# A change to a kernel

A Trainium2 kernel in raw Bass. Each change is traced through the code before it is run; then its result is given, and at the end why.

## The inputs

From the reference program:

~~~python
D_MODEL = 1024
BATCH = 1
SEQ = 256
DEPTH = 2
CHUNK = 64
Q_BLOCK = 128
D_SSM = 512
SSM_GROUP = 16
N_GROUPS = D_SSM // SSM_GROUP
STATE = 64
N_HEADS = 8
HEAD_DIM = 64
D_ATTN = N_HEADS * HEAD_DIM
IDX_HEADS = 8
IDX_DIM = 32
TOPK_MAX = 256
IDX_SCALE = (IDX_HEADS ** -0.5) * (IDX_DIM ** -0.5)
ATTN_SCALE = HEAD_DIM ** -0.5
N_BUCKETS = 32
MAX_DIST = 128
D_FF = 2816
N_BRANCH = 2
IN_SIZES = (D_SSM, D_ATTN, D_ATTN, D_ATTN, IDX_HEADS * IDX_DIM, IDX_DIM, IDX_HEADS, D_MODEL, D_MODEL)
D_IN = sum(IN_SIZES)
ALPHA = (2 * DEPTH) ** 0.25
BETA = (8 * DEPTH) ** -0.25
LN_EPS = 1e-5
kernel_name = "hybrid_s5_dsa_macaron_deepnorm"
_drawn_inputs = setup_inputs
def setup_inputs(seed: int = 0) -> dict:
    key = jax.random.key(seed)
    ks = jax.random.split(key, 24)
    nrm = lambda k, shape, scale: jax.random.normal(k, shape, jnp.float32) * scale
    L_ = DEPTH
    lam_im0 = jnp.pi * jnp.arange(STATE, dtype=jnp.float32)
    return {
        "x": nrm(ks[0], (BATCH, SEQ, D_MODEL), 1.0),
        "ffn1_w_up": nrm(ks[1], (L_, D_MODEL, 2 * D_FF), D_MODEL ** -0.5),
        "ffn1_w_down": nrm(ks[2], (L_, D_FF, D_MODEL), BETA * D_FF ** -0.5),
        "ln1_g": 1.0 + nrm(ks[3], (L_, D_MODEL), 0.02),
        "ln1_b": nrm(ks[4], (L_, D_MODEL), 0.02),
        "w_in": nrm(ks[5], (L_, D_MODEL, D_IN), D_MODEL ** -0.5),
        "ssm_lam_re": -0.5 + nrm(ks[6], (L_, N_GROUPS, STATE), 0.01),
        "ssm_lam_im": lam_im0 + nrm(ks[7], (L_, N_GROUPS, STATE), 0.01),
        "ssm_log_dt": jax.random.uniform(ks[8], (L_, N_GROUPS), jnp.float32,
                                         math.log(1e-3), math.log(1e-1)),
        "ssm_b_re": nrm(ks[9], (L_, N_GROUPS, STATE, SSM_GROUP), (2 * SSM_GROUP) ** -0.5),
        "ssm_b_im": nrm(ks[10], (L_, N_GROUPS, STATE, SSM_GROUP), (2 * SSM_GROUP) ** -0.5),
        "ssm_c_re": nrm(ks[11], (L_, N_GROUPS, SSM_GROUP, STATE), STATE ** -0.5),
        "ssm_c_im": nrm(ks[12], (L_, N_GROUPS, SSM_GROUP, STATE), STATE ** -0.5),
        "ssm_d": nrm(ks[13], (L_, D_SSM), 1.0),
        "ssm_w_glu": nrm(ks[14], (L_, D_SSM, D_SSM), D_SSM ** -0.5),
        "w_branch": nrm(ks[15], (L_, N_BRANCH, D_SSM, D_MODEL), BETA * D_SSM ** -0.5),
        "w_out": nrm(ks[16], (L_, D_MODEL, D_MODEL), BETA * D_MODEL ** -0.5),
        "ln2_g": 1.0 + nrm(ks[17], (L_, D_MODEL), 0.02),
        "ln2_b": nrm(ks[18], (L_, D_MODEL), 0.02),
        "ffn2_w_up": nrm(ks[19], (L_, D_MODEL, 2 * D_FF), D_MODEL ** -0.5),
        "ffn2_w_down": nrm(ks[20], (L_, D_FF, D_MODEL), BETA * D_FF ** -0.5),
        "ln3_g": 1.0 + nrm(ks[21], (L_, D_MODEL), 0.02),
        "ln3_b": nrm(ks[22], (L_, D_MODEL), 0.02),
        "rel_bias": nrm(ks[23], (N_BUCKETS, N_HEADS), 0.5),
    }
def setup_inputs(seed=0):
    import zlib
    import numpy as np
    out = dict(_drawn_inputs(seed))
    spreads = {}
    factors = {'ssm_lam_re': 64.0,
     'ssm_lam_im': 64.0,
     'ssm_log_dt': 64.0,
     'ssm_b_re': 64.0,
     'ssm_b_im': 64.0,
     'ssm_c_re': 64.0,
     'ssm_c_im': 64.0,
     'ssm_w_glu': 3.725,
     'rel_bias': 4.518}
    for name, (base, spread) in spreads.items():
        noise = np.random.default_rng([zlib.crc32(name.encode()), seed]).standard_normal(out[name].shape)
        drawn = base * np.exp(spread * noise) if base else spread * noise
        out[name] = __import__('jax').numpy.asarray(drawn.astype(out[name].dtype))
    for name, factor in factors.items():
        out[name] = (out[name] * factor).astype(out[name].dtype)
    return out
~~~

## The kernel

This version passes the check below. Parts that the changes do not touch are left out, as marked.

~~~python
import math
from contextlib import ExitStack
import concourse.bass as bass
from concourse import mybir
F32 = mybir.dt.float32
F32R = mybir.dt.float32r
BF16 = mybir.dt.bfloat16
ALU = mybir.AluOpType
ACT = mybir.ActivationFunctionType
P = 128
SEQ = 256
D = 1024
DEPTH = 2
D_FF = 2816
# ... lines 15 to 32 left out
NT = SEQ // P
KT = D // P
CW = 256
NC_UP = D_FF // CW
HK = D_FF // P
NJ = N_GROUPS // 2
NQ = D_SSM // P
HALF = SEQ // 2
QW = 1024
RAW = 4
RING = 8
UP_Q = 4 * NC_UP
# ... lines 45 to 51 left out
OUT_Q = KT
MIX_Q = PROJ_Q + 2 * BRANCH_Q + GLU_Q + OUT_Q
MIX0 = FFN_Q
FFN2_0 = MIX0 + MIX_Q
LAYER_Q = FFN2_0 + FFN_Q
GLU0 = MIX0 + PROJ_Q
BRA0 = GLU0 + GLU_Q
BRS0 = BRA0 + BRANCH_Q
# ... lines 60 to 65 stand in the diff
IDX_AT = [(2, 1, 1), (2, 1, 3), (3, 0, 2)]
OUT_AT = [(5, 1, 1), (6, 0, 1), (7, 1, 1), (8, 0, 1)]
ATT_C = 6
SCORES_AT, TRANSPOSE_AT, VALUES_AT = 3, 7, 8
LAST_VALUES_AT = 22
# ... lines 71 to 80 left out
KEYS = [P, SEQ]
# ... lines 82 to 86 left out
def build(nc, A, out):
    sem = nc.alloc_semaphore
    def sb(name, shape, dt=F32):
        return nc.alloc_sbuf_tensor(name, shape, dt)
    raw = sb("raw", [P, RAW, QW])
    ring_at = (nc.sbuf_base + 31) // 32 * 32
# ... lines 93 to 100 stand in the diff
    y_hl = nc.alloc_sbuf_tensor_at("y_hl", [P, 2, NQ, SEQ], F32R, offset=tab_at)
    ys_hl = nc.alloc_sbuf_tensor_at("ys_hl", [P, 2, NQ, SEQ], F32R, offset=tab_at + 4 * NJ * HALF)
    y_h, y_l, ys_h, ys_l = y_hl[:, 0], y_hl[:, 1], ys_hl[:, 0], ys_hl[:, 1]
    b_t = sb("b_t", [P, 4, NQ, P])
    c_t = sb("c_t", [P, 4, NJ, 32])
    k0_t = sb("k0_t", [P, NQ, P])
    ident = sb("ident", [P, P])
    ident_bf = sb("ident_bf", [P, P], BF16)
    cst = sb("cst", [P, 16])
    spare = sb("spare", [P, 4])
    started = sb("started", [P, 3])
    stats = sb("stats", [P, NT, 2, 6])
    end_stats = sb("end_stats", [P, 4, 6])
    mean_var = sb("mean_var", [P, NT, 2])
    var_eps = sb("var_eps", [P, NT, 1])
    rstd = sb("rstd", [P, NT, 1])
# ... lines 117 to 126 left out
    at = [arena]
# ... lines 128 to 135 left out
    hh = place("hh", [P, HK, SEQ], F32R)
    hl_at = at[0]
    hl = place("hl", [P, HK, SEQ], F32R)
    x_cols = nc.alloc_sbuf_tensor_at("x_cols", [P, NT, 2, 512], F32, offset=hl_at + 4 * SEQ * (HK - KT))
    silu = place("silu", [P, NT, CW])
# ... lines 141 to 147 left out
    at[0] = affine_at
    bias_sb = place("bias_sb", [N_HEADS, 2 * SEQ])
    bias_tab = place("bias_tab", [N_HEADS, N_BUCKETS])
    at[0] = arena
# ... lines 152 to 157 left out
    at[0] = qk_at
# ... lines 159 to 164 left out
    at[0] = stg_at
    affine_mix = place("affine_mix", [P, 2, D])
    at[0] = stg_at
# ... lines 168 to 172 left out
    at[0] = relu_at
    prob = place("prob", [P, 2, 3 * P])
    prob_t = place("prob_t", [P, 2, 3, P])
    ssm_at = at[0]
# ... lines 177 to 179 left out
    at[0] = ssm_at
    glu = place("glu", [P, NQ, SEQ])
    ps = nc.alloc_psum_tensor("ps", [P, 8, 512], F32)
    bias_rows = nc.dram_tensor("bias_rows", (N_HEADS, 512), F32, kind="Internal").ap()
    raw_landed = [sem(f"raw_landed{i}") for i in range(RAW)]
    xt_landed = [sem(f"xt_landed{i}") for i in range(2 * NT)]
    x_landed = [sem(f"x_landed{i}") for i in range(NT)]
    g_landed = [sem(f"g_landed{i}") for i in range(2)]
    S = {}
# ... lines 189 to 203 stand in the diff
    def tok(i):
        return slice(i * P, (i + 1) * P)
    def f32(ap):
        return ap.bitcast(F32)
    def used(s):
        return START + s
    def first(l):
        return l * LAYER_Q
    def mix(l, s):
        return l * LAYER_Q + s
    def width(s):
        r = s % LAYER_Q
        return 2 * PROJ[(r - MIX0) // 4][2] if MIX0 <= r < GLU0 else QW
# ... lines 217 to 234 stand in the diff
        else:
            eng.wait_ge(S["pe_used"], used(tile(l, c) + 4))
    def wait_acc(eng, n, s_end, t, half):
        if t == 1 and half == 1:
            eng.wait_ge(S["pe_used"], used(s_end))
        else:
            eng.wait_ge(S["acc_done"], 3 * n + 2 * t + half + 1)
    def xt_part(stage, i, half):
        return part(stage, i, half) - 2 * NT
    def x_cols_half(i, half):
        return x_cols[:, i, half, :].rearrange("p (k n) -> p k n", n=P)
    def xt_half(i, half):
        return ps[:, XT[i] + half, :].rearrange("p (k n) -> p k n", n=P)
# ... lines 248 to 256 left out
    with block:
        @block.sync
        def _(sp):
            def load(passed, s, pairs):
                if s >= RAW:
                    sp.wait_ge(S["split_done"], used(s - RAW + 1) + passed)
# ... lines 263 to 266 left out
            def up_chunk(l, i, s, w, c, tiles=range(4)):
                for q in tiles:
                    dst = raw[:, (s + q) % RAW, :].rearrange("p (t g n) -> p t g n", t=2, g=2)
                    load(RING * i, s + q, [(dst[:, :, g], w[l, :, 2 * q:2 * q + 2, g, c, :]) for g in range(2)])
# ... lines 271 to 283 left out
            def ffn(l, which, n, s0):
                w_up = A[f"ffn{which}_w_up"].rearrange("l (t p) (g c n) -> l p t g c n", p=P, g=2, c=NC_UP)
                w_dn = A[f"ffn{which}_w_down"].rearrange("l (k p) (h n) -> l k p h n", p=P, h=2)
                for c in range(PEEL):
                    if n == 0 and c == 0:
# ... lines 289 to 294 left out
                        sp.dma_start(ident[:, :], A["ident"]).then_inc(S["ident_landed"], 16)
# ... lines 296 to 345 left out
        def _(act):
            def split_hi(i, s):
                w = width(s)
                act.wait_ge(raw_landed[s % RAW], 32 * (2 * i + s // RAW + 1))
                if s >= RING:
                    act.wait_ge(S["pe_used"], used(s - RING + 1) + RING * i)
                nc.scalar.copy(whi[:, s % RING, 0:w], raw[:, s % RAW, 0:w]).then_inc(S["hi_done"], 1)
            def splits(s, n=4):
                for q in range(n):
                    split_hi(0, s + q)
            def x_hi(t, i, halves=range(2)):
                for half in halves:
# ... lines 358 to 379 stand in the diff
            def prepare_b(l, q):
                act.wait_ge(S["bt_done"], NQ * l + q + 1)
                nc.scalar.copy(b_t[:, :, q, :], ps[:, 0, :].rearrange("p (v n) -> p v n", v=4)
                               ).then_inc(S["bt_ready"], 1)
            def transition(stage, s, l=None):
                splits(s, 4)
                x_hi(stage, 0)
                splits(s + 4, 4)
                if l is not None:
# ... lines 389 to 405 stand in the diff
                    prepare_b(prep, NQ - 1)
            def proj_read(l, c, t):
                wait_proj(act, l, c, t)
                name, col, w = PROJ[c]
                src = ps[:, proj_bank(c, t), :]
                ins = None
                if name == "u":
                    ins = nc.scalar.copy(stg[:, c % 2, t, :], src)
                elif name == "idx":
                    nh = IDX_HEADS * IDX_DIM
                    nc.scalar.copy(stg[:, c % 2, t, 0:nh], src[:, 0:nh])
                    nc.scalar.copy(stg[:, c % 2, t, nh:nh + P].rearrange("p (r n) -> p r n", r=4),
# ... lines 418 to 447 left out
            def bu_copy(l, half):
                act.wait_ge(S["bu_done"], 2 * l + half + 1)
                for q in (2 * half, 2 * half + 1):
                    at = (q % 2) * SEQ
                    src = ps[:, BU:BU + 4, at:at + SEQ].rearrange("p r (v n) -> p v r n", v=2)
                    nc.scalar.copy(turned_in(q), src).then_inc(S["bu_read"], 1)
            def relu_read(l, n):
# ... lines 455 to 461 left out
                for hd in heads:
                    at = hd // 4 * P if n == 0 else 0
# ... lines 464 to 506 left out
            def ya_hi(l, p):
                act.wait_ge(S["pv_done"], N_PAIRS * l + p + 1)
                nc.scalar.copy(ya_h[:, p, :], ps[:, PV, 0:SEQ]).then_inc(S["yah_done"], 1)
            def load_table(func):
                nc.scalar.activation(started[:, 2:3], started[:, 0:1], func)
            def mixer(l):
# ... lines 513 to 540 left out
                def gelu(g):
# ... lines 542 to 546 left out
                    nc.scalar.copy(y_h[:, cols, :], u_t[:, cols, :]).then_inc(S["yh_done"], 1)
# ... lines 548 to 574 left out
                for g in range(2):
                    if g == 0:
                        act.wait_ge(S["gm_done"], l + 1)
                    else:
                        act.wait_ge(S["pe_used"], used(mix(l, GLU0 + GLU_Q)))
# ... lines 580 to 588 left out
                def m_hi(t):
                    act.wait_ge(S["mt_done"], NT * l + t + 1)
                    nc.scalar.mul(xh[:, :, tok(t)], merged_view(t), 0.5).then_inc(S["mh_done"], 1)
# ... lines 592 to 603 left out
            nc.scalar.copy(whi[:, 0, 0:512], raw[:, 0, 0:512]).then_inc(S["first_hi"], 1)
            act.wait_ge(raw_landed[0], 32)
            nc.scalar.copy(whi[:, 0, 512:1024], raw[:, 0, 512:1024]).then_inc(S["hi_done"], 1)
# ... lines 607 to 612 left out
            for l in range(DEPTH):
# ... lines 614 to 618 left out
                if following is not None:
                    transition(3 * following, first(following))
        @block.tensor
        def _(pe):
# ... lines 623 to 626 left out
            def w(ring, s, a, b):
                return ring[:, s % RING, a:b]
            def wait_split(s, i=0):
                pe.wait_ge(S["split_done"], used(s + 1) + RING * i)
            def x_transpose(stage, i, halves=range(2)):
                for half in halves:
                    pe.wait_ge(S["tok_ready"], ready(stage, i, half))
                    for k in range(4 * half, 4 * half + 4):
# ... lines 635 to 655 stand in the diff
                        k = 2 * q + kk
                        a, b2 = kk * 512, kk * 512 + 512
                        ins = split_mm(ps[:, 2 * b + t, :], xh[:, k, tok(t)], xl[:, k, tok(t)],
                                       w(whi, s + q, a, b2), w(wlo, s + q, a, b2), k == 0, k == KT - 1)
                    if t == 1:
                        ins.then_inc(S["pe_used"], 1)
                    if q == 1 and between is not None:
# ... lines 663 to 671 stand in the diff
                    return nc.tensor.matmul(ps[:, t, :], a[:, k, tok(t)], w(ring, q, at, at + 512),
                                            start=start, stop=stop)
                pe.wait_ge(S["xh_done"], part(0, 0, 0))
                pe.wait_ge(S["first_hi"], 1)
                product(xh, whi, 0, 0, 0, start=True)
                pe.wait_ge(S["x_ready"], part(0, 0, 0))
                product(xl, whi, 0, 0, 0)
                pe.wait_ge(S["first_lo"], 1)
                product(xh, wlo, 0, 0, 0)
                pe.wait_ge(S["hi_done"], 1)
                product(xh, whi, 0, 1, 0)
                product(xl, whi, 0, 1, 0)
                wait_split(0)
                product(xh, wlo, 0, 1, 0)
# ... lines 686 to 692 left out
                ins.then_inc(S["pe_used"], 1)
                for q in range(1, 4):
                    for t in range(NT):
# ... lines 696 to 698 left out
                        for k in (2 * q, 2 * q + 1):
                            for a in (xh, xl):
                                product(a, whi, q, k, t)
                        if t == 0:
                            wait_split(q)
                        for k in (2 * q, 2 * q + 1):
                            ins = product(xh, wlo, q, k, t, stop=k == KT - 1)
                        if t == 1:
                            ins.then_inc(S["pe_used"], 1)
# ... lines 708 to 722 stand in the diff
                                   w(whi, s, n * 512, n * 512 + 512), w(wlo, s, n * 512, n * 512 + 512),
                                   k == 0, k == last)
                return ins
            def last_tiles(s, k0, n, t, ah, al):
                for half in range(2):
                    cols = slice(half * 512, half * 512 + 512)
                    for k in range(k0, n):
                        if t == 0 and half == 0:
                            wait_split(s + k)
                        ins = split_mm(ps[:, ACC[t] + half, :], ah[:, k, tok(t)], al[:, k, tok(t)],
                                       whi[:, (s + k) % RING, cols], wlo[:, (s + k) % RING, cols], k == 0, k == n - 1)
                        if t == 1 and half == 1:
                            ins.then_inc(S["pe_used"], 1)
                    if t == 0 or half == 0:
                        ins.then_inc(S["acc_done"], 1)
            def late_pass(f, s, k0, n, ah, al, stage, prep):
                for k in range(k0, n - LAST_K):
                    if k % 2 == 0:
                        pe.wait_ge(S["h_split"], steps(f, k // 2) + 1)
                    wait_split(s + k)
                    wide_k(s + k, k, 0, ah, al, ACC[0], n - 1)
                if prep is not None:
                    prepare_quarter(prep, f, NQ - 1)
                pe.wait_ge(S["h_split"], steps(f, NC_UP - 1) + 1)
                last_tiles(s, n - LAST_K, n, 0, ah, al)
                for k in range(k0, n - (END_K if stage is None else LAST_K)):
# ... lines 749 to 754 stand in the diff
                    end_tiles(s, n - END_K, n, ah, al)
            def end_tiles(s, k0, n, ah, al):
                def piece(bank, a, b, tiles, start=False):
                    at = a % 512 if bank else 0
                    for k in tiles:
                        ins = split_mm(ps[:, bank, at:at + b - a], ah[:, k, tok(1)], al[:, k, tok(1)],
                                       whi[:, (s + k) % RING, a:b], wlo[:, (s + k) % RING, a:b],
                                       start and k == tiles[0], k == n - 1)
                        if bank == 0 or b - a == 512 and k >= n - END_K and k < n - LAST_K and a == 512:
                            ins.then_inc(S["pe_used"], 1)
                    return ins
                piece(ACC[1], 0, 512, range(k0, n)).then_inc(S["acc_done"], 1)
                piece(ACC[1] + 1, 512, 1024, range(k0, n - LAST_K))
                piece(ACC[1] + 1, 512, 768, range(n - LAST_K, n)).then_inc(S["rest_done"], 1)
                piece(0, 768, 1024, range(n - LAST_K, n), True)
# ... lines 770 to 776 stand in the diff
                    pe.wait_ge(S["k0_ready"], NQ * l + q)
                for v in range(4):
                    ins = nc.tensor.transpose(ps[:, 0, v * P:v * P + P], b_bar[:, v, :], ident[:, :])
                ins.then_inc(S["bt_done"], 1)
# ... lines 781 to 785 left out
                                           start=False, stop=True)
                ins.then_inc(S["k0_done"], 1)
            def ffn(f, stage, s0, following, prep):
                if f == 0:
# ... lines 790 to 803 stand in the diff
                        pe.wait_ge(S["h_split"], steps(f, k // 2) + 1)
                    wait_split(s + k)
# ... lines 806 to 813 stand in the diff
            def proj_transpose(l, c):
                for t in range(NT):
                    pe.wait_ge(S["proj_read"], 2 * NPROJ * l + 2 * c + t + 1)
                    if c > 0:
                        pe.wait_ge(S["pt_read"], 4 * l + 2 * (c - 1) + t + 1)
                    for k in range(3 if c == 1 else 4):
                        ins = nc.tensor.transpose(ps[:, PT + t, k * P:k * P + P],
                                                  stg[:, c % 2, t, k * P:k * P + P], ident[:, :])
                    ins.then_inc(S["pt_done"], 1)
            def ssm_in(l, half):
                if half == 0:
                    pe.wait_ge(S["pt_read"], 4 * l + 2)
                    pe.wait_ge(S["bt_ready"], NQ * (l + 1))
# ... lines 827 to 829 left out
                for q in (2 * half, 2 * half + 1):
                    u = u_t[:, q, :].rearrange("p (c e) -> p c e", e=2)
                    for v in range(2):
                        at = (q % 2) * SEQ + v * HALF
# ... lines 834 to 840 left out
            def ssm_out(l, q):
                pe.wait_ge(S["states_ready"], NQ * l + q + 1)
                if q == 0:
                    pe.wait_ge(S["proj_read"], 2 * NPROJ * l + 8)
                    pe.wait_ge(S["k0_ready"], NQ * (l + 1))
# ... lines 846 to 857 left out
            def idx_scores(l, n):
# ... lines 859 to 864 left out
                for hd in heads:
                    rows = slice(32 * (hd % 4), 32 * (hd % 4) + 32)
                    at = hd // 4 * P if n == 0 else 0
# ... lines 868 to 933 left out
            def gate_product(l):
                pe.wait_ge(S["y_split"], 2 * l + 2)
                wait_split(mix(l, GLU0 + GLU_Q - 1))
                for m in range(4):
                    for k in range(4):
# ... lines 939 to 942 left out
                        if m == 3 and k % 2 == 1:
                            ins.then_inc(S["pe_used"], 1)
                        elif m == 1 and k == 3:
                            ins.then_inc(S["gm_done"], 1)
            def turned_projection(l, c):
# ... lines 948 to 951 left out
                for k in range(KT):
# ... lines 953 to 966 left out
                    if k % 2 == 1:
                        ins.then_inc(S["pe_used"], 1)
                    hooks(l, c, k // 4, k % 4)
            def mixer(l):
                stage = 3 * l + 1
                order = [(0, 0), (1, 0), (0, 1), (1, 1)] + [(c, t) for c in range(2, NPROJ) for t in range(NT)]
                for c, t in order:
# ... lines 974 to 980 left out
                    for q in range(4):
# ... lines 982 to 984 left out
                        if c == 0 and q % 2 == 0:
                            pe.wait_ge(S["x_ready"], part(stage, t, q // 2))
# ... lines 987 to 991 left out
                        if t == 1:
                            ins.then_inc(S["pe_used"], 1)
# ... lines 994 to 1000 left out
                for t in range(NT):
                    if t == 1:
                        pe.wait_ge(S["proj_read"], 2 * NPROJ * (l + 1))
                    for k in range(BRANCH_Q):
                        wait_split(mix(l, BRA0 + k))
                        ins = wide_k(mix(l, BRA0 + k), k, t, ya_h, ya_l, 4 - 4 * t, BRANCH_Q - 1)
                        if t == 1:
                            ins.then_inc(S["pe_used"], 1)
# ... lines 1009 to 1011 left out
                for t in range(NT):
                    for k in range(BRANCH_Q):
                        wait_split(mix(l, BRS0 + k))
                        ins = wide_k(mix(l, BRS0 + k), k, t, ys_h, ys_l, 2 + 4 * t, BRANCH_Q - 1)
                        if t == 1:
                            ins.then_inc(S["pe_used"], 1)
# ... lines 1018 to 1029 left out
                for k in range(OUT_Q - LAST_K):
                    ins = wide_k(mix(l, OUT0 + k), k, 1, xh, xl, ACC[1], OUT_Q - 1)
                    ins.then_inc(S["pe_used"], 1)
                x_transpose(3 * l + 2, 0)
                last_tiles(mix(l, OUT0), OUT_Q - LAST_K, OUT_Q, 1, xh, xl)
            def merged_transpose(l, t):
                pe.wait_ge(S["merged_ready"], NT * l + t + 1)
                for k in range(KT):
                    bank = 4 - 4 * t + k // 4
# ... lines 1039 to 1054 left out
        def _(dve):
# ... lines 1056 to 1063 left out
            def split_lo(i, s):
                w = width(s)
                dve.wait_ge(S["hi_done"], s + 1 + RING * i)
                nc.vector.tensor_tensor(wlo[:, s % RING, 0:w], raw[:, s % RAW, 0:w],
                                        f32(whi[:, s % RING, 0:w]), ALU.subtract
                                        ).then_inc(S["split_done"], 1)
            def splits(s, n=4):
                for q in range(n):
                    split_lo(0, s + q)
            def x_lo(stage, i, halves=range(2)):
                for half in halves:
                    k = slice(4 * half, 4 * half + 4)
# ... lines 1076 to 1099 stand in the diff
                for j in range(2):
                    cols = slice(512 * j, 512 * j + 512)
                    wait_acc(dve, n, s_end, i, j)
                    link(nc.vector.scalar_tensor_tensor(out=x[:, i, cols], in0=x[:, i, cols], scalar=ALPHA,
                                                        in1=ps[:, ACC[i] + j, :], op0=ALU.mult, op1=ALU.add))
# ... lines 1105 to 1110 left out
                link(nc.vector.scalar_tensor_tensor(out=x[:, i, :], in0=x[:, i, :],
                                                    scalar=mean_var[:, i, 0:1], in1=aff[:, 0, :],
                                                    op0=ALU.subtract, op1=ALU.mult))
                if between is not None:
# ... lines 1115 to 1121 left out
            def end_norm(n, s_end, aff):
                def residual(a, b, bank):
                    at = a % 512
# ... lines 1125 to 1135 left out
                dve.wait_ge(S["pe_used"], used(s_end))
# ... lines 1137 to 1157 left out
            def clamp(l):
                dve.wait_ge(S["par_landed"], 16 * (l + 1))
                nc.vector.tensor_scalar(small[:, 0, :], params[:, 0, :], LAM_MAX, None, ALU.min
                                        ).then_inc(S["lam_ready"], 1)
            def negate_c(l):
                dve.wait_ge(S["c_landed"], 16 * (l + 1))
                nc.vector.tensor_scalar(c_t[:, 1, :, :], c_t[:, 1, :, :], -1.0, None, ALU.mult
                                        ).then_inc(S["ct_ready"], 1)
            def prepare_k0(l, q):
                dve.wait_ge(S["k0_done"], NQ * l + q + 1)
                for r in range(4):
                    rows = slice(32 * r, 32 * r + 32)
# ... lines 1170 to 1186 stand in the diff
                        prepare_k0(prep, PREP[k])
                if prep is not None:
                    prepare_k0(prep, NQ - 1)
            def ssm_turn(l, q, first=None, second=None):
                dve.wait_ge(S["bu_read"], NQ * l + q + 1)
# ... lines 1192 to 1197 left out
                if first is not None:
                    first()
                link(nc.vector.tensor_tensor(g, g, co, ALU.mult))
                if second is not None:
# ... lines 1202 to 1212 left out
            def idx_add(l, n):
# ... lines 1214 to 1224 left out
                nc.vector.tensor_tensor(out, a, b, ALU.add).then_inc(S["idx_added"], 1)
# ... lines 1226 to 1260 left out
            def mixer(l):
# ... lines 1262 to 1277 left out
                def gate_merge(t):
                    if t == 0:
                        dve.wait_ge(S["bra_done"], l + 1)
                    else:
                        dve.wait_ge(S["pe_used"], used(mix(l, BRA0 + BRANCH_Q)))
                    ga = gates[:, t, 1, :].rearrange("p (b n) -> p b n", b=2)
                    nc.vector.scalar_tensor_tensor(out=ga, in0=ga, scalar=1.0, in1=ps[:, 4 - 4 * t:6 - 4 * t, :],
                                                   op0=ALU.add, op1=ALU.mult).then_inc(S["bra_read"], 1)
                for j in range(SLOTS):
# ... lines 1287 to 1316 left out
                    if j == 18:
                        dve.wait_ge(S["y_used"], NQ * (l + 1))
                        dve.wait_ge(S["d_landed"], 16 * (l + 1))
# ... lines 1320 to 1356 left out
                def merge(t):
                    if t == 0:
                        dve.wait_ge(S["brs_done"], l + 1)
                    else:
                        dve.wait_ge(S["pe_used"], used(mix(l, BRS0 + BRANCH_Q)))
# ... lines 1362 to 1380 left out
            nc.vector.memset(started[:, 1:2], 0.0).then_inc(S["pe_used"], START)
# ... lines 1382 to 1402 left out
            nc.vector.tensor_copy(ident_bf[:, :], ident[:, :]).then_inc(S["const_ready"], 1)
# ... lines 1404 to 1416 left out
        def _(pool):
# ... lines 1418 to 1454 left out
            def prepare(l):
                if l == 0:
                    pool.wait_ge(S["split_done"], used(1))
# ... lines 1458 to 1460 left out
                pool.dma_start(params[:, :, :], A["ssm_params"][l]).then_inc(S["par_landed"], 16)
                pool.dma_start(d_col[:, :], A["ssm_d_cols"][l]).then_inc(S["d_landed"], 16)
                if l == 0:
                    gather_bias()
                pool.wait_ge(S["par_landed"], 16 * (l + 1))
                pool.wait_ge(S["lam_ready"], l + 1)
# ... lines 1467 to 1509 left out
                pool.dma_start(b_raw[:, :, :, :], A["ssm_b_rows"][l]).then_inc(S["b_landed"], 16)
                pool.dma_start(c_t[:, 0:2, :, :], A["ssm_c_rows"][l]).then_inc(S["c_landed"], 16)
                n = 1
                while n < HALF:
                    step = min(NJ, 4 * P // n)
                    for j in range(0, NJ, step):
# ... lines 1516 to 1520 left out
                        c0, s0 = tab_c[:, js, 0:n], tab_s[:, js, 0:n]
# ... lines 1522 to 1533 left out
                pool.wait_ge(S["b_landed"], 16 * (l + 1))
# ... lines 1535 to 1587 left out
            def states(l):
# ... lines 1589 to 1593 left out
                pool.wait_ge(S["split_done"], used(mix(l, MIX0 + RING + 16)))
# ... lines 1595 to 1660 left out
~~~

## The check

Each version is built for the chip and then run in the instruction-level simulator with its race detector on. The run must end, and the outputs must be finite and agree with the reference within bounds. A version can fail by a data race, a semaphore race, a deadlock, NaN or inf, wrong values, a read of memory that it has not written, or a refusal by the build. The simulator fills memory that was never written with NaN and refuses most reads of bytes that still belong to an earlier tile. The race detector takes semaphore waits and drains, with what follows from them, as order. Queue order serves between TensorE's matmuls and transposes, except in the row-tile case below; on another engine it does not order a compute instruction's write after an earlier compute instruction's read, whatever the distance. It also counts as data races, when nothing orders them, two engines on one PSUM bank and 32-partition quadrant, reads included; two matmuls from different row tiles of one tiling mode into one bank and quadrant; and two Pool instructions in which different Q7 cores both read or both write the same 16 partitions, the cores being counted from each operand's start partition. A wait on an engine's compute instruction covers its earlier compute instructions. Most reads of SBUF or PSUM bytes last written under another tensor's name are refused, padding included.

## Change 1, to the kernel above

~~~diff
--- before.py
+++ after.py
@@ -60,6 +60,7 @@
 OUT0 = BRS0 + BRANCH_Q
 PEEL = 3
 LOOP_I = (NC_UP - PEEL) // 2
+OLD_C = 2
 PAIR_IN = [(2, 0, 0), (2, 0, 3)]
 TURN_AT = [(1, 1, 1), (2, 0, 1)]
 TURNED = {2: 0, 3: 6}
@@ -93,8 +94,8 @@
     whi = sb("whi", [P, RING, QW], F32R)
     wlo = sb("wlo", [P, RING, QW], F32R)
     x = sb("x", [P, NT, D])
-    xh = sb("xh", [P, KT, SEQ], F32R)
-    xl = sb("xl", [P, KT, SEQ], F32R)
+    x_hl = sb("x_hl", [P, 2, KT, SEQ], F32R)
+    xh, xl = x_hl[:, 0], x_hl[:, 1]
     tab_at = (nc.sbuf_base + 31) // 32 * 32
     tab_c = sb("tab_c", [P, NJ, HALF])
     tab_s = sb("tab_s", [P, NJ, HALF])
@@ -189,15 +190,16 @@
     for name in ("first_landed first_hi first_lo hi_done split_done pe_used rest_done ident_landed const_landed affine_landed const_ready tok_ready "
                  "xt_done xh_done x_ready up_done silu_done h_ready ht_done hh_done h_split acc_done "
                  "var_ready rstd_ready dve_chain pool_chain out_done bias_built bias_stored "
-                 "par_landed b_landed c_landed d_landed lam_ready "
+                 "gate_low up_low gate_sum gate_silu up_sum up_h par_landed b_landed c_landed d_landed lam_ready "
                  "angle_ready sincos_ready bbar_ready bt_done bt_ready ct_ready k0_done k0_ready ca_ready "
                  "proj_done proj_read pt_done pt_read bu_done bu_read decay_ready scan_done states_ready y_used "
                  "idx_done relu_done weighted idx_added mask_ready mask_set s_done neg_max_ready exp_done prt_done prt_read "
                  "pv_done inv_ready prob_ready yah_done ya_split bra_read y_sum gelu_done yh_done y_split gm_done "
                  "tanh_done glu_ready ysh_done ys_split brs_done bra_done merged_ready mt_done mh_done m_split").split():
         S[name] = sem(name)
-    ACC = [2, 6]
-    XT = [4, 6]
+    ACC = [2, 4]
+    XT = [0, 6]
+    UP_BANKS = [(0, 6), (2, 4)]
     BU, PV, TB, YB = 2, 3, 5, 6
     TP = [5, 3]
     PT = 6
@@ -217,18 +219,25 @@
     def tile(l, c):
         return mix(l, MIX0 + 4 * c)
     def proj_bank(c, t):
-        return (4 if c == 1 else 0) + t
+        return (2 if c == 1 else 0) + t
     def ready(stage, i=NT - 1, half=1):
         return 2 * (NT * (stage - 1) + i) + half + 1
     def part(stage, i, half):
         return 2 * NT * stage + (NT * half + i if stage == 0 else 2 * i + half) + 1
     def steps(f, c):
         return f * NC_UP + c
-    def wait_up(eng, i, f, s, c, t):
+    def by_tokens(f, c):
+        return OLD_C * f + c
+    def by_features(f, c):
+        return (NC_UP - OLD_C) * f + c - OLD_C
+    def halves(b, g):
+        banks = slice(UP_BANKS[b][g], UP_BANKS[b][g] + 2)
+        return ps[:, banks, 0:SEQ], ps[:, banks, SEQ:2 * SEQ]
+    def wait_up(eng, f, s, c, t):
         if t == 0:
-            eng.wait_ge(S["up_done"], steps(f, c) + 1)
+            eng.wait_ge(S["up_done"], by_tokens(f, c) + 1)
         else:
-            eng.wait_ge(S["pe_used"], used(s + 4) + RING * i)
+            eng.wait_ge(S["pe_used"], used(s + 4))
     def wait_proj(eng, l, c, t):
         if t == 0:
             eng.wait_ge(S["proj_done"], l * NPROJ + c + 1)
@@ -358,22 +367,35 @@
                     act.wait_ge(S["xt_done"], xt_part(t, i, half))
                     nc.scalar.copy(xh[:, 4 * half:4 * half + 4, tok(i)], xt_half(i, half)
                                    ).then_inc(S["xh_done"], 1)
-            def h_hi(f, c, b):
-                act.wait_ge(S["ht_done"], steps(f, c) + 1)
-                nc.scalar.copy(hh[:, bass.ds(2 * c, 2), :],
-                               ps[:, 4 + b, :].rearrange("p (k n) -> p k n", k=2)).then_inc(S["hh_done"], 1)
-            def up_chunk(i, f, s, c, b, first=False):
+            def h_hi(f, c):
+                act.wait_ge(S["ht_done"], by_tokens(f, c) + 1)
+                nc.scalar.copy(hh[:, 2 * c:2 * c + 2, :],
+                               ps[:, 4 + c, :].rearrange("p (k n) -> p k n", k=2)).then_inc(S["hh_done"], 1)
+            def token_chunk(f, s, c):
                 for t in range(NT):
-                    wait_up(act, i, f, s, c, t)
-                    if not first:
-                        act.wait_ge(S["h_ready"], 2 * steps(f, c) + t - 1)
-                    nc.scalar.activation(silu[:, t, :], ps[:, 2 * b + t, 0:CW], ACT.Silu
+                    wait_up(act, f, s, c, t)
+                    if c > 0:
+                        act.wait_ge(S["h_ready"], 2 * by_tokens(f, c) + t - 1)
+                    nc.scalar.activation(silu[:, t, :], ps[:, 2 * c + t, 0:CW], ACT.Silu
                                          ).then_inc(S["silu_done"], 1)
                     if t == 0:
                         for q in range(4):
-                            split_hi(i, s + RING + q)
-                if not first:
-                    h_hi(f, c - 1, 1 - b)
+                            split_hi(0, s + RING + q)
+                if c > 0:
+                    h_hi(f, c - 1)
+            def feature_chunk(i, f, s, c, b):
+                split_hi(i, s + RING)
+                split_hi(i, s + RING + 1)
+                act.wait_ge(S["pe_used"], used(s + 4) + RING * i)
+                nc.scalar.copy(silu[:, :, :], halves(b, 0)[1]).then_inc(S["gate_low"], 1)
+                act.wait_ge(S["h_split"], steps(f, c))
+                nc.scalar.copy(h[:, 0, :, :], halves(b, 1)[1]).then_inc(S["up_low"], 1)
+                act.wait_ge(S["gate_sum"], by_features(f, c) + 1)
+                nc.scalar.activation(silu[:, :, :], silu[:, :, :], ACT.Silu).then_inc(S["gate_silu"], 1)
+                split_hi(i, s + RING + 2)
+                act.wait_ge(S["up_h"], by_features(f, c) + 1)
+                nc.scalar.copy(hh[:, bass.ds(2 * c, 2), :], h[:, 0, :, :]).then_inc(S["hh_done"], 1)
+                split_hi(i, s + RING + 3)
             def prepare_angles(l):
                 act.wait_ge(S["angle_ready"], l + 1)
                 nc.scalar.activation(small[:, 6:8, :], small[:, 4:6, :], ACT.Sin).then_inc(S["sincos_ready"], 1)
@@ -389,17 +411,18 @@
                     proj_read(l, 0, 0)
                 x_hi(stage, 1)
             def ffn(f, s0, prep):
-                for c in range(PEEL):
-                    up_chunk(0, f, s0 + 4 * c, c, c % 2, first=c == 0)
+                for c in range(OLD_C):
+                    token_chunk(f, s0 + 4 * c, c)
                     if c == 1 and prep is not None:
                         prepare_angles(prep)
+                h_hi(f, OLD_C - 1)
+                for c in range(OLD_C, PEEL):
+                    feature_chunk(0, f, s0 + 4 * c, c, c % 2)
                 with act.Fori(0, LOOP_I) as i:
                     for e in range(2):
-                        up_chunk(i, f, s0 + 4 * (PEEL + e), 2 * i + PEEL + e, (PEEL + e) % 2)
+                        feature_chunk(i, f, s0 + 4 * (PEEL + e), 2 * i + PEEL + e, (PEEL + e) % 2)
                 for k in range(HK - RING):
                     splits(s0 + UP_Q + RING + k, 1)
-                    if k == 5:
-                        h_hi(f, NC_UP - 1, (NC_UP - 1) % 2)
                     if prep is not None and k in PREP:
                         prepare_b(prep, PREP[k])
                 if prep is not None:
@@ -635,21 +658,17 @@
                         ins = nc.tensor.transpose(ps[:, XT[i] + half, (k % 4) * P:(k % 4 + 1) * P],
                                                   x[:, i, k * P:(k + 1) * P], ident[:, :])
                     ins.then_inc(S["xt_done"], 1)
-            def h_transpose(f, c, b, reused=True):
-                if reused:
-                    pe.wait_ge(S["h_split"], steps(f, c) - 1)
-                pe.wait_ge(S["h_ready"], 2 * steps(f, c) + 2)
+            def h_transpose(f, c):
+                pe.wait_ge(S["h_ready"], 2 * by_tokens(f, c) + 2)
                 for k in range(2):
                     for i in range(NT):
-                        ins = nc.tensor.transpose(ps[:, 4 + b, k * SEQ + i * P:k * SEQ + (i + 1) * P],
-                                                  h[:, b, i, k * P:(k + 1) * P], ident[:, :])
+                        ins = nc.tensor.transpose(ps[:, 4 + c, k * SEQ + i * P:k * SEQ + (i + 1) * P],
+                                                  h[:, c, i, k * P:(k + 1) * P], ident[:, :])
                 ins.then_inc(S["ht_done"], 1)
-            def up_pass(i, f, s, c, b, t, wait_bank=True, between=None, stage=None):
-                if wait_bank:
-                    pe.wait_ge(S["h_ready"], 2 * steps(f, c - 2) + t + 1)
+            def up_pass(s, b, t, between=None, stage=None):
                 for q in range(4):
                     if t == 0:
-                        wait_split(s + q, i)
+                        wait_split(s + q)
                     if stage is not None and q % 2 == 0:
                         pe.wait_ge(S["x_ready"], part(stage, t, q // 2))
                     for kk in range(2):
@@ -663,9 +682,25 @@
                         between()
                 if t == 0:
                     ins.then_inc(S["up_done"], 1)
-            def up_chunk(i, f, s, c, b):
-                for t in range(NT):
-                    up_pass(i, f, s, c, b, t)
+            def feature_chunk(i, f, s, c, b, first=False):
+                if first:
+                    pe.wait_ge(S["h_ready"], 2 * by_tokens(f, 0) + NT)
+                else:
+                    pe.wait_ge(S["h_split"], steps(f, c - 2) + 1)
+                for q in range(4):
+                    wait_split(s + q, i)
+                    for kk in range(2):
+                        k = 2 * q + kk
+                        for g in range(2):
+                            for m in range(2):
+                                bank, at = UP_BANKS[b][g] + m, kk * 512 + g * CW + m * P
+                                nc.tensor.matmul(ps[:, bank, :], w(whi, s + q, at, at + P), x_hl[:, :, k, :],
+                                                 start=k == 0, stop=False)
+                                ins = nc.tensor.matmul(ps[:, bank, 0:SEQ], w(wlo, s + q, at, at + P), xh[:, k, :],
+                                                       start=False, stop=k == KT - 1)
+                    ins.then_inc(S["pe_used"], 1)
+                    if q == 1 and first:
+                        h_transpose(f, OLD_C - 1)
             def opening():
                 def product(a, ring, q, k, t, start=False, stop=False):
                     at = k % 2 * 512
@@ -708,15 +743,15 @@
                         elif q == 3:
                             ins.then_inc(S["up_done"], 1)
                 pe.wait_ge(S["ident_landed"], 16)
-                up_pass(0, 0, 4, 1, 1, 0, False)
-                up_pass(0, 0, 4, 1, 1, 1, False)
-                h_transpose(0, 0, 0, False)
+                up_pass(4, 1, 0)
+                up_pass(4, 1, 1)
+                h_transpose(0, 0)
             def first_chunks(f, s, stage):
-                up_pass(0, f, s, 0, 0, 0, False, None, stage)
-                up_pass(0, f, s + 4, 1, 1, 0, False, lambda: x_transpose(stage, 1))
-                up_pass(0, f, s, 0, 0, 1, False, None, stage)
-                up_pass(0, f, s + 4, 1, 1, 1, False)
-                h_transpose(f, 0, 0, False)
+                up_pass(s, 0, 0, None, stage)
+                up_pass(s + 4, 1, 0, lambda: x_transpose(stage, 1))
+                up_pass(s, 0, 1, None, stage)
+                up_pass(s + 4, 1, 1)
+                h_transpose(f, 0)
             def wide_k(s, k, t, ah, al, bank, last):
                 for n in range(2):
                     ins = split_mm(ps[:, bank + n, :], ah[:, k, tok(t)], al[:, k, tok(t)],
@@ -749,6 +784,9 @@
                     ins = wide_k(s + k, k, 1, ah, al, ACC[1], n - 1)
                     ins.then_inc(S["pe_used"], 1)
                 if stage is not None:
+                    if prep is not None:
+                        pe.wait_ge(S["bt_ready"], NQ * (prep + 1))
+                        pe.wait_ge(S["k0_ready"], NQ * (prep + 1))
                     x_transpose(stage, 0)
                     last_tiles(s, n - LAST_K, n, 1, ah, al)
                 else:
@@ -770,7 +808,7 @@
             def prepare_quarter(l, f, q):
                 pe.wait_ge(S["bbar_ready"], NQ * l + q + 1)
                 if q == 0:
-                    pe.wait_ge(S["h_ready"], 2 * steps(f, NC_UP - 1) + NT)
+                    pe.wait_ge(S["h_split"], steps(f, NC_UP - 1) + 1)
                     pe.wait_ge(S["ct_ready"], l + 1)
                 else:
                     pe.wait_ge(S["bt_ready"], NQ * l + q)
@@ -790,14 +828,11 @@
                     opening()
                 else:
                     first_chunks(f, s0, stage)
-                for c in range(2, PEEL):
-                    up_chunk(0, f, s0 + 4 * c, c, c % 2)
-                    h_transpose(f, c - 1, (c - 1) % 2, False)
+                for c in range(OLD_C, PEEL):
+                    feature_chunk(0, f, s0 + 4 * c, c, c % 2, c == OLD_C)
                 with pe.Fori(0, LOOP_I) as i:
                     for e in range(2):
-                        c = 2 * i + PEEL + e
-                        up_chunk(i, f, s0 + 4 * (PEEL + e), c, (PEEL + e) % 2)
-                        h_transpose(f, c - 1, (PEEL + e - 1) % 2)
+                        feature_chunk(i, f, s0 + 4 * (PEEL + e), 2 * i + PEEL + e, (PEEL + e) % 2)
                 s = s0 + UP_Q
                 for k in range(HK - RING):
                     if k % 2 == 0:
@@ -806,8 +841,6 @@
                     for t in range(NT):
                         ins = wide_k(s + k, k, t, hh, hl, ACC[t], HK - 1)
                     ins.then_inc(S["pe_used"], 1)
-                    if k == 5:
-                        h_transpose(f, NC_UP - 1, (NC_UP - 1) % 2)
                     if prep is not None and k in PREP:
                         prepare_quarter(prep, f, PREP[k])
                 late_pass(f, s, HK - RING, HK, hh, hl, following, prep)
@@ -1076,24 +1109,41 @@
                     dve.wait_ge(S["xh_done"], part(stage, i, half))
                     nc.vector.tensor_tensor(xl[:, k, tok(i)], xt_half(i, half), f32(xh[:, k, tok(i)]), ALU.subtract
                                             ).then_inc(S["x_ready"], 1)
-            def h_lo(f, c, b):
+            def h_lo(f, c):
                 dve.wait_ge(S["hh_done"], steps(f, c) + 1)
-                k = bass.ds(2 * c, 2)
-                nc.vector.tensor_tensor(hl[:, k, :], ps[:, 4 + b, :].rearrange("p (k n) -> p k n", k=2),
+                k = slice(2 * c, 2 * c + 2)
+                nc.vector.tensor_tensor(hl[:, k, :], ps[:, 4 + c, :].rearrange("p (k n) -> p k n", k=2),
                                         f32(hh[:, k, :]), ALU.subtract).then_inc(S["h_split"], 1)
-            def up_chunk(i, f, s, c, b, first=False, early=False):
+            def token_chunk(f, s, c):
                 for t in range(NT):
-                    dve.wait_ge(S["silu_done"], 2 * steps(f, c) + t + 1)
-                    if not early:
-                        dve.wait_ge(S["ht_done"], steps(f, c) - 1)
-                    nc.vector.scalar_tensor_tensor(out=h[:, b, t, :], in0=silu[:, t, :], scalar=0.5,
-                                                   in1=ps[:, 2 * b + t, CW:2 * CW], op0=ALU.mult,
+                    dve.wait_ge(S["silu_done"], 2 * by_tokens(f, c) + t + 1)
+                    nc.vector.scalar_tensor_tensor(out=h[:, c, t, :], in0=silu[:, t, :], scalar=0.5,
+                                                   in1=ps[:, 2 * c + t, CW:2 * CW], op0=ALU.mult,
                                                    op1=ALU.mult).then_inc(S["h_ready"], 1)
                     if t == 0:
                         for q in range(4):
-                            split_lo(i, s + RING + q)
-                if not first:
-                    h_lo(f, c - 1, 1 - b)
+                            split_lo(0, s + RING + q)
+                if c > 0:
+                    h_lo(f, c - 1)
+            def feature_chunk(i, f, s, c, b):
+                split_lo(i, s + RING)
+                split_lo(i, s + RING + 1)
+                dve.wait_ge(S["gate_low"], by_features(f, c) + 1)
+                nc.vector.tensor_tensor(silu[:, :, :], halves(b, 0)[0], silu[:, :, :], ALU.add
+                                        ).then_inc(S["gate_sum"], 1)
+                dve.wait_ge(S["up_low"], by_features(f, c) + 1)
+                nc.vector.tensor_tensor(h[:, 0, :, :], halves(b, 1)[0], h[:, 0, :, :], ALU.add
+                                        ).then_inc(S["up_sum"], 1)
+                split_lo(i, s + RING + 2)
+                dve.wait_ge(S["up_sum"], by_features(f, c) + 1)
+                dve.wait_ge(S["gate_silu"], by_features(f, c) + 1)
+                nc.vector.scalar_tensor_tensor(out=h[:, 0, :, :], in0=silu[:, :, :], scalar=0.5, in1=h[:, 0, :, :],
+                                               op0=ALU.mult, op1=ALU.mult).then_inc(S["up_h"], 1)
+                split_lo(i, s + RING + 3)
+                dve.wait_ge(S["hh_done"], steps(f, c) + 1)
+                k = bass.ds(2 * c, 2)
+                nc.vector.tensor_tensor(hl[:, k, :], h[:, 0, :, :], f32(hh[:, k, :]), ALU.subtract
+                                        ).then_inc(S["h_split"], 1)
             def norm(n, s_end, i, aff, between=None):
                 if n == 0:
                     dve.wait_ge(x_landed[i], 16)
@@ -1170,17 +1220,18 @@
                     ins = nc.vector.tensor_copy(k0_t[rows, q, rows], ps[rows, 1, 256:288])
                 ins.then_inc(S["k0_ready"], 1)
             def ffn(f, s0, prep):
-                for c in range(PEEL):
-                    up_chunk(0, f, s0 + 4 * c, c, c % 2, first=c == 0, early=c < 2)
+                for c in range(OLD_C):
+                    token_chunk(f, s0 + 4 * c, c)
                     if c == 0 and prep is not None:
                         clamp(prep)
+                h_lo(f, OLD_C - 1)
+                for c in range(OLD_C, PEEL):
+                    feature_chunk(0, f, s0 + 4 * c, c, c % 2)
                 with dve.Fori(0, LOOP_I) as i:
                     for e in range(2):
-                        up_chunk(i, f, s0 + 4 * (PEEL + e), 2 * i + PEEL + e, (PEEL + e) % 2)
+                        feature_chunk(i, f, s0 + 4 * (PEEL + e), 2 * i + PEEL + e, (PEEL + e) % 2)
                 for k in range(HK - RING):
                     splits(s0 + UP_Q + RING + k, 1)
-                    if k == 5:
-                        h_lo(f, NC_UP - 1, (NC_UP - 1) % 2)
                     if k == 0 and prep is not None:
                         negate_c(prep)
                     if prep is not None and k in PREP:
~~~

### Trace

1. Hunks in order.
- Constants: `OLD_C = 2`.
- SBUF: `x_hl` replaces `xh` and `xl`, which become views of it.
- Semaphores: `gate_low up_low gate_sum gate_silu up_sum up_h` are added. `ACC` goes from [2, 6] to [2, 4], `XT` from [4, 6] to [0, 6], and `UP_BANKS = [(0, 6), (2, 4)]` is new.
- Helpers: `proj_bank` puts c=1 at banks 2, 3. `by_tokens`, `by_features` and `halves` are new. `wait_up` loses `i`.
- ACT: `token_chunk` for c=0,1; `feature_chunk` for c=2..10; the `h_hi` at k=5 is removed.
- PE: `h_transpose` only for c=0,1; `up_pass` loses its bank wait; a new `feature_chunk`; new waits in `late_pass`; a changed wait in `prepare_quarter`; the k=5 transpose is removed.
- DVE: the matching `token_chunk`, `feature_chunk` and removals.

2. SBUF and operands. `x_hl` holds the same bytes as the two old tensors. The moving operand `x_hl[:, :, k, :]` is 2×256 = 512 columns into one 512-column bank, which fits one bank. The next matmul adds `wlo`·`xh` into 0:256. `start=k == 0` stands on the first matmul of each bank, and the Trainium skill's PSUM page says such a matmul clears the whole bank's bits over the quadrants it writes, so the sums over k are right. Each DVE add has one PSUM input (`halves(b, g)[0]`) and one SBUF input, which is legal.

3. Counts. `h_ready` now gets 4 per FFN. Chunk 1 on ACT waits for `2 * by_tokens(f, 1) + t - 1` = 4f+1+t, that is, chunk 0's read of `silu[:, t]`. `hh_done` and `h_split` still get 11 per FFN: two from `h_hi`/`h_lo` and nine from feature chunks. `by_features` gives 9f+c-2 for nine chunks. All agree.

4. Does the token-to-feature handover deadlock? DVE's `h_lo(f, 1)` waits for `hh_done`, ACT waits for `ht_done`, and PE issues `h_transpose(f, 1)` after q=1 of chunk 2. That needs splits s0+8 and s0+9, made in token chunk 0. Splits s0+12..15 come from token chunk 1. No cycle.

5. Banks of the first chunks. Chunk 0 uses banks 0, 1 and chunk 1 uses 2, 3; transposes go to 4 and 5. Chunk 2 (b=0) uses 0, 1, 6, 7: its first wait, `h_ready` >= 4f+2, covers banks 0, 1, and banks 6, 7 were released by the `x_ready` waits of `up_pass(s, 0, 1, None, stage)`. Chunk 3 (b=1) uses 2..5 and waits `h_split` >= steps(f,1)+1, after `h_lo(f, 1)` has read bank 5; chunk 1's reads of 2, 3 lie before it. Closed.

6. Inside a feature chunk. `silu` is rewritten by `gate_low` of c; its last reader, DVE's `up_h` of c-1, was waited for by ACT before `hh_done` of c-1. `h[:, 0]` is rewritten by `up_low` after `h_split` >= steps(f,c), that is, chunk c-1 finished. DVE reads the low halves only after `gate_low` and `up_low`, so ACT and DVE are not in one bank together. The in-place DVE product waits on `up_sum` and `gate_silu`. The last subtract waits on `hh_done`, which follows `up_h`. Closed.

7. Middle trip, i=1, e=0: c=5, b=1, banks 2..5. PE waits `h_split` >= steps(f,3)+1; chunk 3 was the last user of those banks, and its DVE subtract follows all its bank reads. Closed.

8. Last trips: i=3 gives c=9 (b=1, banks 2..5) and c=10 (b=0, banks 0, 1, 6, 7). PE's chunk 10 waits `h_split` >= steps(f,8)+1, and for splits s0+40..43. DVE's chunk c makes splits s0+4c+8..s0+4c+11, so those four come from chunk 8. Nothing in PE's chunk 10 waits for ACT or DVE work of chunk 9.

9. PE then enters the down projection with s = s0+44. At k=0 it executes the wait `h_split` >= steps(f,0)+1, long met, then `wait_split(s + k)` for s0+44, then `wide_k(s + k, k, t, hh, hl, ACC[t], HK - 1)`: t=0 writes banks 2, 3 and t=1 writes banks 4, 5. These are chunk 9's gate and up banks. What orders those writes after chunk 9's reads?

10. Split s0+44 is chunk 9's first: DVE runs `split_lo(i, s + RING)` and `split_lo(i, s + RING + 1)` before it waits `gate_low` and reads banks 2, 3 in `gate_sum`. ACT likewise issues `split_hi(i, s + RING)` before it copies `halves(b, 0)[1]`. So split_done for s0+44 covers none of chunk 9's four PSUM reads. k=1 needs s0+45, also before the reads. Only k=2 (s0+46) follows `gate_sum` and `up_sum` on DVE, two trips too late.

11. Could another path close it? `split_hi` of s0+44 needs `pe_used` of s0+37, which orders ACT behind PE, not PE behind ACT. The old code issued `h_transpose(f, c - 1, ...)` after chunk 10, whose `h_ready` wait covered the DVE read of chunk 9; that call has gone from the loop. The lines from `with pe.Fori` to `wide_k` are all printed, and hold no other wait. The loop is PE's own, with nothing in it that names another engine. The gap stands for ACT's `gate_low` and `up_low` and DVE's `gate_sum` and `up_sum`.

12. Time does not help: chunk 10's 64 matmuls may let chunk 9 finish first, but the detector accepts semaphore order only. The Trainium skill's PSUM page also requires engines on one bank and quadrant to be kept apart by semaphores.

13. Remaining places. `prepare_quarter` writes banks 0, 1 after `h_split` of chunk 10: ordered. `x_transpose(stage, 0)` now writes banks 0, 1 after `bt_ready` and `k0_ready` of the last quarter: ordered. In the mixer's end, ACC[1] at 4, 5 follows the merged transpose there; its `m_split` waits are left out. `proj_bank` at 2, 3 meets `BU`, as banks 4, 5 did; some of those lines are left out too.

14. Forecast: the arithmetic and counts hold and no cycle appears. The down projection's first two k steps write banks 2..5 with nothing ordering them after chunk 9's PSUM reads. This is met in the very first FFN on every schedule of waits, so a data race is expected.

Verdict before the run: it fails with a data race (chance of passing: 6 in 100).

### Result

The version failed with a data race.

~~~text
PsumBankConflict: PSUM bank conflict (core 0): PE WRITE(ps) and the earlier Activation READ(ps) both use PSUM bank 2, partitions 0-31, and nothing orders them: the earlier instruction is Activation instruction #89 and engine PE is only synchronized with Activation instructions through #87.
Prior Instruction I-1500 : ACT TensorCopy wait:S[pe_used]>=R[Activation_tmp_1497] out=[dt.float32@silu_54_set:[[512, 128], [1, 512]]] in=[dt.float32@ps_set+1280:[[4096, 128], [512, 2], [1, 256]]]  update:S[gate_low]++1
Current Instruction I-3467 :  PE Matmult wait:S[split_done]>=46 out=[dt.float32@ps_set+1024:[[4096, 128], [1, 512]]] in=[dt.float32r@whi_set+4096:[[8192, 128], [1, 512]], dt.float32r@hh_51_set:[[5632, 128], [1, 128]]] start_tensor_calc=True stop_tensor_calc=False tile_size=(128, 128) tile_position=(0, 0) 
~~~

## Trying a fix

Steps 9 to 11 found it: PE `I-3467`, at k=0 of the down projection, writes bank 2 with `split_done` alone, while ACT `I-1500` is chunk 9's `gate_low` copy. PE must first await chunk 9's last `h_split`, which follows all four PSUM reads of banks 2..5.

~~~diff
--- before.py
+++ after.py
@@ -835,4 +835,5 @@
                         feature_chunk(i, f, s0 + 4 * (PEEL + e), 2 * i + PEEL + e, (PEEL + e) % 2)
                 s = s0 + UP_Q
+                pe.wait_ge(S["h_split"], steps(f, NC_UP - 2) + 1)
                 for k in range(HK - RING):
                     if k % 2 == 0:
~~~

Chunk 9's `h_split` follows `gate_sum` and `up_sum` on DVE, which waited for `gate_low` and `up_low`, so banks 2..5 are free at k=0. No cycle arises: chunk 9 needs `pe_used` only through s0+39, issued before the new wait. No count changes. Banks 0, 1, 6 and 7 already wait for chunk 10 where printed. The remaining risk is a hidden fault in the mixer, whose bank waits are partly left out. Chance of passing: 77 in 100.

The patched version passed the check.

The run confirms that the added wait cures the race; the version was not run on a chip. "must" is too strong: chunk 9's `up_sum` would also cover its four PSUM reads. Nor is it `split_done` alone: k=0 also waits for chunk 0's `h_split`. The wait also holds k=0 to k=2 behind chunk 9's product and subtract, and k=3 behind its subtract, which the banks do not need. The loop's old `h_split` waits reach only chunk 6, and PE's chunk 10 wait for chunk 8's `h_split` already covers them.

## Why change 1 failed

The Trainium skill's PSUM page gives the rule: a TensorE write at the same time as another engine's access in one bank and quadrant is an unarbitrated hardware error. Before the change, `h_transpose(f, c - 1, ...)` after chunk 10 waited on chunk 9's `h_ready`, which covered its reads.

On hardware the run can raise that error and return wrong data whenever the two overlap; whether they would overlap was not tried.

The trace in hindsight. Steps 8 to 11 decided it, and step 11 names the lost `h_transpose` wait correctly.

Step 5 is false for f=0: "banks 6, 7 were released by the `x_ready` waits of `up_pass(s, 0, 1, None, stage)`". At f=0 PE runs `opening()`, whose printed `up_pass(4, 1, 0)` and `up_pass(4, 1, 1)` pass no stage.

Step 6's reason for `silu` does not hold at c=2: there is no `up_h` of chunk 1, and the last reader is token chunk 1's product. There the order comes from ACT's `h_hi(f, OLD_C - 1)`, whose `ht_done` wait follows PE's wait on that product's `h_ready`.

Step 12's "semaphore order only" is too narrow, since the check also takes drains as order; the printed lines between the loop and `wide_k` hold none.

Step 13's mixer remarks also rested on left-out lines; the patched version's pass shows no fault there. The message names only bank 2; by the code, chunk 9's reads of banks 3, 4 and 5 share the gap, and the patched version orders them too.

To carry over. When a change removes an instruction, list the waits that went with it, and check that the next writer of each reused PSUM bank is still ordered, directly or through another engine's waits, after the other engines' last accesses there. A wait for something made before those accesses, such as the split here, does not order it.
